# A change to a kernel

A Trainium2 kernel in raw Bass. Each change is traced through the code before it is run; then its result is given, and at the end why.

## The inputs

From the reference program:

~~~python
D_MODEL = 1024
BATCH = 1
SEQ = 2048
DEPTH = 1
CHUNK = 64
Q_BLOCK = 128
MLA_HEADS = 8
MLA_NOPE = 64
MLA_ROPE = 32
MLA_V = 64
MLA_Q_RANK = 256
MLA_KV_RANK = 128
ROPE_THETA = 10000.0
D_MLA = MLA_HEADS * MLA_V
HG_HEADS = 4
HG_DK = 128
HG_DV = 128
D_HG = HG_HEADS * HG_DV
D_MIX = D_MLA + D_HG
IN_SIZES = (MLA_Q_RANK, MLA_KV_RANK, MLA_ROPE, HG_HEADS * HG_DK, HG_HEADS * HG_DV, HG_HEADS * HG_DK, HG_HEADS * HG_DV)
IN_COLS = sum(IN_SIZES)
N_GROUPS = 4
EXPERTS_PER_GROUP = 8
N_EXPERTS = N_GROUPS * EXPERTS_PER_GROUP
TOP_K = 2
D_EXPERT = 512
MOE_BLOCK = 128
RMS_EPS = 1e-6
LN_EPS = 1e-5
ALPHA = (2.0 * DEPTH) ** 0.25
BETA = (8.0 * DEPTH) ** -0.25
kernel_name = "hybrid_mla_hgrn2_hiermoe_deepnorm"
~~~

The reference program's inputs, by name, type and shape:

~~~text
x: float32 [1, 2048, 1024]
positions: int32 [1, 2048]
w_in: float32 [1, 1024, 2464]
q_norm_g: float32 [1, 256]
w_uq: float32 [1, 256, 768]
kv_norm_g: float32 [1, 128]
w_ukv: float32 [1, 128, 1024]
mla_out_g: float32 [1, 512]
hg_lb_logits: float32 [2, 512]
hg_norm_g: float32 [1, 128]
w_out: float32 [1, 1024, 1024]
ln1_g: float32 [1, 1024]
ln1_b: float32 [1, 1024]
w_router_group: float32 [1, 1024, 4]
b_router_group: float32 [1, 4]
w_router_expert: float32 [1, 1024, 32]
b_router_expert: float32 [1, 32]
w1: float32 [1, 32, 1024, 512]
w3: float32 [1, 32, 1024, 512]
w2: float32 [1, 32, 512, 1024]
ln2_g: float32 [1, 1024]
ln2_b: float32 [1, 1024]
~~~

## The kernel

This version passes the check below. Parts that the changes do not touch are left out, as marked.

~~~python
from contextlib import ExitStack
import numpy as np
import concourse.bass as bass
from concourse import mybir
F32 = mybir.dt.float32
I32 = mybir.dt.int32
U32 = mybir.dt.uint32
F32R = mybir.dt.float32r
ALU = mybir.AluOpType
ACT = mybir.ActivationFunctionType
AX = mybir.AxisListType.X
P = 128
SEQ, DM = 2048, 1024
KT = DM // P
Q_RANK, KV_RANK, ROPE = 256, 128, 32
NOPE, VD, HEADS = 64, 64, 8
HG, DK = 4, 128
D_HG = HG * DK
NG, EPG = 4, 8
NE = NG * EPG
DE = 512
NT = SEQ // P
# ... lines 23 to 29 left out
SPAN = 256
NS = SEQ // SPAN
C = 32
NC = SPAN // C
# ... lines 34 to 37 left out
R_EXPERT, R_GROUP, R_BLOCK = 0, NE, 2 * NE
# ... lines 39 to 43 left out
class Hold:
    def __init__(self, op, cell, sem):
        self.op, self.cell, self.sem = op, cell, sem
    def __call__(self, eng, before):
        eng.wait_ge(self.sem, before)
        if self.op == "memset":
            ins = eng.memset(self.cell[:, 0:1], 0.0)
# ... lines 51 to 56 stand in the diff
    s = np.arange(P)
    c["causal"] = ((s[:, None] <= s[None, :]) & (s[:, None] // C == s[None, :] // C)).astype(np.float32)
# ... lines 59 to 98 left out
def phase_0(nc, t, d):
    with ExitStack() as ctx:
        sb = lambda name, shape, dt=F32: ctx.enter_context(nc.sbuf_tensor(name, shape, dt))
        sem = lambda name: ctx.enter_context(nc.semaphore(name))
# ... lines 103 to 163 left out
                step(v.tensor_scalar(t["trig"][:], t["trig"][:], col(C_SIGN), None, ALU.mult))
# ... lines 165 to 171 stand in the diff
        xT = sb("xT", [P, KT, SPAN])
# ... lines 173 to 184 left out
        am = sb("am", [P, 2, HG, P])
# ... lines 186 to 191 stand in the diff
        crs = sb("crs", [P, 2, SPAN])
# ... lines 193 to 195 left out
        x_loaded = sem("x_loaded"); x_turned = sem("x_turned")
# ... lines 197 to 200 left out
        cum = sem("cum"); carry = sem("carry"); gsum_ready = sem("gsum_ready"); gf_ready = sem("gf_ready"); centred = sem("centred")
        ep_ready = sem("ep_ready"); en_ready = sem("en_ready"); scaled = sem("scaled"); init = sem("a_init")
        k_turned = sem("k_turned"); kt_ready = sem("kt_ready"); a_done = sem("a_done"); a_ready = sem("a_ready")
# ... lines 204 to 208 left out
        with nc.Block() as block:
            @block.sync
            def _(sp):
                sp.dma_start(xt[:], xd[0]).then_inc(x_loaded, 16)
                def span(m, last):
                    if not last:
                        sp.wait_ge(x_turned, m * 4 + 4)
# ... lines 216 to 222 stand in the diff
            @block.tensor
            def _(pe):
                def turn_x(m):
                    pe.wait_ge(x_loaded, m * 16 + 16)
# ... lines 227 to 239 left out
                def project_f(step):
                    h, part = divmod(step, 4)
# ... lines 242 to 253 left out
                def span(m, last):
# ... lines 255 to 289 left out
                    else:
# ... lines 291 to 297 stand in the diff
                                            start=(j == lo), stop=(j == hi - 1))
                    ins.then_inc(c_sum, 1)
                    pe.wait_ge(scaled, m * 3 + 3)
# ... lines 301 to 332 left out
                    for c in range(NC):
# ... lines 334 to 343 left out
                        if not last:
                            if c == 0:
                                pe.wait_ge(a_ready, m * 2 + 2)
                            for step in (2 * c, 2 * c + 1) if c < NC - 1 else range(2 * c, 16):
                                project_f(step)
                    pe.wait_ge(osq, m * 2 + 2)
# ... lines 350 to 356 stand in the diff
            def _(act):
                def xT_part(m):
                    for n in range(0, 4, 2):
                        act.wait_ge(x_turned, m * 4 + 1 + n)
# ... lines 361 to 388 stand in the diff
                        b = B[(2 + h) % 4][:, 0:SPAN]
# ... lines 390 to 396 stand in the diff
                        nc.scalar.square(csq[:, n, :], B[b][:, 0:SPAN]).then_inc(c_sq, 1)
# ... lines 398 to 400 left out
                    for i in range(2):
# ... lines 402 to 412 stand in the diff
                        o = OB[i][:].rearrange("p (h n) -> p h n", h=HG)
                        nc.scalar.copy(ot[:, :, i * P:(i + 1) * P], o).then_inc(o_ready, 1)
                        nc.scalar.square(en[:, :, i * P:(i + 1) * P], o).then_inc(osq, 1)
                    for n in range(2):
# ... lines 417 to 423 stand in the diff
            def _(pool):
                nc.gpsimd.memset(state[:, 1], 0.0).then_inc(init, 1)
                nc.gpsimd.memset(lmx[:, :, NC:NC + 1], 0.0).then_inc(init, 1)
            @block.vector
            def _(v):
# ... lines 429 to 434 left out
                def span(m, last):
# ... lines 436 to 438 left out
                    v.reciprocal(gate[:], gate[:]).then_inc(sig_f, 1)
# ... lines 440 to 453 stand in the diff
                    v.wait_ge(carry, m * 2 + 2)
# ... lines 455 to 462 stand in the diff
                    values(1)
# ... lines 464 to 513 left out
                    v.reciprocal(rs[:], rs[:]).then_inc(r_steps, 1)
                    v.wait_ge(r_steps, m * 3 + 1)
                    v.wait_ge(o_ready, m * 2 + 2)
                    v.scalar_tensor_tensor(ot[:], ot[:], t["ghg"][:, 0:1], rs[:], ALU.mult, ALU.mult).then_inc(r_steps, 1)
# ... lines 518 to 528 stand in the diff
FIRST_BANK = [sum(BANKS[:n]) for n in range(len(ITEMS) + 1)]
NI, NBK = len(ITEMS), FIRST_BANK[len(ITEMS)]
def phase_b(nc, t, d):
    with ExitStack() as ctx:
        sb = lambda name, shape, dt=F32: ctx.enter_context(nc.sbuf_tensor(name, shape, dt))
        sem = lambda name: ctx.enter_context(nc.semaphore(name))
        psum = lambda name, n=512: ctx.enter_context(nc.psum_tensor(name, [P, n], F32))
# ... lines 536 to 552 left out
        w_loaded = sem("w_loaded"); folded = sem("folded"); rope_copied = sem("rope_copied")
        prep = sem("prep"); prep_act = sem("prep_act"); prep_dve = sem("prep_dve")
        s_done = sem("s_done"); masked = sem("masked"); mx_part = sem("mx_part"); mx_all = sem("mx_all"); nmx_ready = sem("nmx_ready")
        exp_done = sem("exp_done"); t_done = sem("t_done"); t_dve = sem("t_dve"); t_act = sem("t_act")
        pv_done = sem("pv_done"); rs_ready = sem("rs_ready"); rin_ready = sem("rin_ready"); o_out = sem("o_out")
        wq_d = d["w_uq"].rearrange("g (k p) x c -> g p k x c", p=P)
        wkv_d = d["w_ukv"]
# ... lines 560 to 581 stand in the diff
            def _(pe):
                for c in range(4):
# ... lines 584 to 598 stand in the diff
                        elif kind == "q":
# ... lines 600 to 620 left out
                    def weigh(n, gr):
# ... lines 622 to 625 left out
                        pe.wait_ge(t_dve if u % 2 == 0 else t_act, g * (NBK // 2) + u // 2 + 1)
                        for i in range(min(4, q + 1 - 4 * gr)):
                            kt_ = 4 * gr + i
                            ins = pe.matmul(OB[n % 2][:, 0:VD], prT[:, n % 2, kt_, :], vp[:, kt_, x * VD:(x + 1) * VD],
# ... lines 630 to 638 stand in the diff
                            for j in range(BANKS[n]):
# ... lines 640 to 647 left out
                        for gr in range(4):
                            if gr < turns:
# ... lines 650 to 663 stand in the diff
                        if kind == "k":
                            ins = nc.scalar.copy(kT[0:64, x, c * 512:(c + 1) * 512], b[0:64, :])
# ... lines 666 to 670 left out
                    for n in range(NI + 1):
# ... lines 672 to 681 left out
                        if n >= 1:
                            m = n - 1
                            for gr in range(BANKS[m]):
                                u = FIRST_BANK[m] + gr
                                if u % 2 == 1:
                                    w = min(4, ITEMS[m][1] + 1 - 4 * gr)
                                    act.wait_ge(t_done, g * NBK + u + 1)
                                    if m >= 2:
# ... lines 690 to 699 stand in the diff
                            v.tensor_tensor(qT[64:128, x, c * 512:(c + 1) * 512], S[n % 4][64:128, :],
                                            t["trig"][64:128, c * 512:(c + 1) * 512], ALU.mult).then_inc(prep_dve, 1)
                    for n in range(NI + 2):
# ... lines 703 to 709 stand in the diff
                                v.wait_ge(s_done, g * NBK + u + 1)
# ... lines 711 to 729 left out
                        if n >= 2:
# ... lines 731 to 734 left out
                            v.wait_ge(rs_ready, g * NI + m + 1)
                            v.reciprocal(rin[:, m:m + 1], rsa[:, m:m + 1]).then_inc(rin_ready, 1)
                            v.wait_ge(pv_done, g * NI + m + 1)
# ... lines 738 to 758 stand in the diff
        sd = sb("sd", [P, 2])
        rstd = sb("rstd", [P, 2])
        hT = sb("hT", [P, 2, KT, P])
        A = [psum(f"cA{i}") for i in range(1)]
# ... lines 763 to 770 stand in the diff
        rT = d["rT"].rearrange("(h p) n -> p h n", p=P)
# ... lines 772 to 777 stand in the diff
                step(m, False, False)
            step(STEPS - 1, False, True)
        with nc.Block() as block:
# ... lines 781 to 791 stand in the diff
                        sp.wait_ge(h_ready, m * 2 + 1 + i)
                        sp.dma_start(hd[m, i], hp[:, i]).then_inc(stored[i], 16)
                with sp.Fori(0, STEPS - 1) as m:
                    step(m, False)
                step(STEPS - 1, True)
                for i in range(2):
                    sp.wait_ge(stored[i], 16 * STEPS)
# ... lines 799 to 816 stand in the diff
                    pe.wait_ge(hT_act, n)
                    for half in range(2):
                        for k in range(4):
                            ins = pe.transpose(H[half][:, k * P:(k + 1) * P], hp[:, i, (4 * half + k) * P:(4 * half + k + 1) * P], t["ident"][:])
                        ins.then_inc(h_turned, 1)
# ... lines 822 to 838 stand in the diff
                        route(m * 2 - 1, 1)
                    project(m, 1)
# ... lines 841 to 848 stand in the diff
                logits(NT - 2, 0)
                route(NT - 1, 1)
# ... lines 851 to 859 stand in the diff
                    nc.scalar.copy(hT[:, i, 4:8, :], H[1][:].rearrange("p (k n) -> p k n", k=4)).then_inc(hT_act, 1)
                def attention(m, first):
                    for i in range(2):
# ... lines 863 to 869 stand in the diff
                        act.wait_ge(a_rs, m)
                    nc.scalar.activation(ars[:], ass[:], ACT.Sqrt, scale=1.0 / 512, bias=t["cols"][:, C_REPS:C_REPS + 1]).then_inc(a_root, 1)
                    for i in range(2):
# ... lines 873 to 875 left out
                        nc.scalar.activation(an[:, i, :], ap[:, i, :], ACT.Copy, scale=ars[:, i:i + 1]).then_inc(a_norm, 1)
                def step(m, first, last):
                    for i in range(2):
# ... lines 879 to 885 stand in the diff
# ... lines 886 to 888 left out
# ... lines 889 to 896 stand in the diff
            def _(pool):
                with pool.Fori(0, STEPS) as m:
                    for i in range(2):
                        pool.wait_ge(h_steps, m * 4 + 2 * i + 2)
# ... lines 901 to 907 stand in the diff
                    v.tensor_copy(hT[:, i, 0:4, :], H[0][:].rearrange("p (k n) -> p k n", k=4)).then_inc(hT_dve, 1)
# ... lines 909 to 925 stand in the diff
                        v.wait_ge(mixed, m * 2 + 1 + i)
                        v.wait_ge(x_loaded, m * 16 + 16)
# ... lines 928 to 942 left out
                        v.tensor_scalar(hp[:, i], hp[:, i], mv[:, i, 0:1], rstd[:, i:i + 1], ALU.subtract, ALU.mult).then_inc(h_steps, 1)
                        v.wait_ge(h_steps, m * 4 + 2 * i + 1)
                        v.tensor_tensor(hp[:, i], hp[:, i], g1[:], ALU.mult).then_inc(h_steps, 1)
# ... lines 946 to 956 stand in the diff
                logged(NT - 1)
def phase_d(nc, t, d):
    with ExitStack() as ctx:
        sb = lambda name, shape, dt=F32: ctx.enter_context(nc.sbuf_tensor(name, shape, dt))
        sem = lambda name: ctx.enter_context(nc.semaphore(name))
        rows = sb("d_rows", [P, 2 * NE + P])
        before = sb("d_before", [P, P])
# ... lines 964 to 976 left out
        wt = ctx.enter_context(nc.psum_tensor("dW", [P, 512], F32))
# ... lines 978 to 984 stand in the diff
# ... lines 985 to 1044 left out
                pairs = lambda a, w: a.rearrange("p n k -> p (n k)").unsqueeze(2).broadcast_to([P, NT * 2, w])
                count = lambda w: rows[:, R_BLOCK:R_BLOCK + w].unsqueeze(1).broadcast_to([P, NT * 2, w])
# ... lines 1047 to 1055 left out
                step(v.tensor_scalar(t["last"][:], bend[:, NE - 1:NE], -1.0, None, ALU.add))
# ... lines 1057 to 1063 left out
                step(v.tensor_copy(packed[:], order[:, 3:]))
# ... lines 1065 to 1071 stand in the diff
                act.wait_ge(steps, at["gexp"])
                nc.scalar.activation(gexp[:], gexp[:], ACT.Exp).then_inc(exps, 1)
                act.wait_ge(steps, at["de"])
                nc.scalar.activation(ee[:], de[:], ACT.Exp).then_inc(exps, 1)
            @block.tensor
            def _(pe):
                pe.wait_ge(steps, at["both"])
                b = both[:].rearrange("p n e -> p (n e)")
                pe.matmul(wt[:], before[:], b, start=True, stop=True).then_inc(ranks, 1)
                pe.matmul(al[:], t["ones"][:], b, start=True, stop=True).then_inc(ranks, 1)
# ... lines 1082 to 1088 stand in the diff
                    sp.dma_start(dst[:], d[src]).then_inc(loaded, 16)
def phase_e(nc, t, d):
    with ExitStack() as ctx:
        sb = lambda name, shape, dt=F32: ctx.enter_context(nc.sbuf_tensor(name, shape, dt))
        sem = lambda name: ctx.enter_context(nc.semaphore(name))
        psum = lambda name, n=512: ctx.enter_context(nc.psum_tensor(name, [P, n], F32))
        class Weights:
# ... lines 1096 to 1103 left out
            def words(self, o):
                return self.raw[:, bass.ds((o & 1) * self.k, self.k)]
# ... lines 1106 to 1364 left out
def phase_f(nc, t, d):
    TS = 4
    with ExitStack() as ctx:
        sb = lambda name, shape, dt=F32: ctx.enter_context(nc.sbuf_tensor(name, shape, dt))
        sem = lambda name: ctx.enter_context(nc.semaphore(name))
        g2 = sb("g2", [P, DM]); b2 = sb("b2", [P, DM])
        idx = sb("fidx", [P, TS, 2], U32); gt = sb("fgt", [P, TS, 2])
        yg = sb("yg", [P, TS, 2, DM])
        hs = sb("fhs", [P, TS, DM])
        z = sb("fz", [P, TS, DM])
# ... lines 1375 to 1381 stand in the diff
        M = NT // TS
        def steps(eng, step):
# ... lines 1384 to 1387 left out
        is_first = lambda m: isinstance(m, int) and m == 0
        is_last = lambda m: isinstance(m, int) and m == M - 1
        with nc.Block() as block:
# ... lines 1391 to 1412 left out
            def _(pool):
                hold = Hold("add", t["cell"], held)
# ... lines 1415 to 1441 left out
            def _(act):
                def weigh(m, i):
                    act.wait_ge(gt_ready, m + 1)
                    act.wait_ge(got[i], m * 32 + 32)
                    nc.scalar.activation(yg[:, i, 0], yg[:, i, 0], ACT.Copy, scale=gt[:, i, 0:1]).then_inc(first, 1)
# ... lines 1447 to 1458 stand in the diff
                    for i in range(TS):
                        earlier = i >= 1 or not is_first(m)
# ... lines 1461 to 1473 left out
            def _(v):
                hold = Hold("memset", t["cell"], held_v)
# ... lines 1476 to 1479 left out
                def combine(m, i):
# ... lines 1481 to 1501 left out
                    hold(v, n)
                    v.bn_aggr(mv[:, i], st[:, i]).then_inc(aggr, 1)
# ... lines 1504 to 1514 stand in the diff
                def step(m):
# ... lines 1516 to 1528 left out
def build(nc, d):
    with ExitStack() as ctx:
        t = {}
        def keep(ctx, name, shape, dt=F32):
# ... lines 1533 to 1539 left out
        with ExitStack() as attn:
# ... lines 1541 to 1546 left out
            with ExitStack() as proj:
# ... lines 1548 to 1550 left out
                    keep(proj, name, [P, n])
# ... lines 1552 to 1558 stand in the diff
            phase_b(nc, t, d)
# ... lines 1560 to 1563 left out
        for name, shape, dt in (("gates", [P, NT, 2], F32), ("slots", [P, NT, 2], U32),
                                ("tok", [P, NBP], I32), ("bexp", [P, NBP], I32), ("ords", [P, NBP], I32),
                                ("last", [P, 1], I32), ("idle", [P, 1], I32)):
# ... lines 1567 to 1582 left out
    for name, shape, dt in SCRATCH:
# ... lines 1584 to 1588 left out
~~~

## The check

Each version is built for the chip and then run in the instruction-level simulator with its race detector on. The run must end, and the outputs must be finite and agree with the reference within bounds. A version can fail by a data race, a semaphore race, a deadlock, NaN or inf, wrong values, a read of memory that it has not written, or a refusal by the build. The simulator fills memory that was never written with NaN and refuses most reads of bytes that still belong to an earlier tile.

## Change 1, to the kernel above

~~~diff
--- before.py
+++ after.py
@@ -51,6 +51,9 @@
         else:
             ins = eng.tensor_tensor(self.cell[:, 3:4], self.cell[:, 4:5], self.cell[:, 4:5], ALU.add)
         ins.then_inc(self.sem, 1)
+def since(eng, sem, count):
+    if not isinstance(count, int) or count > 0:
+        eng.wait_ge(sem, count)
 def shape_constants():
     c = {}
     c["ident"] = np.eye(P, dtype=np.float32)
@@ -165,7 +168,10 @@
 def phase_a(nc, t, d):
     with ExitStack() as ctx:
         sb = lambda name, shape, dt=F32: ctx.enter_context(nc.sbuf_tensor(name, shape, dt))
-        sem = lambda name: ctx.enter_context(nc.semaphore(name))
+        sems = []
+        def sem(name):
+            sems.append(nc.alloc_semaphore(name))
+            return sems[-1]
         psum = lambda name: ctx.enter_context(nc.psum_tensor(name, [P, 512], F32))
         wi = t["wi"]
         xt = sb("xt", [P, 2, DM])
@@ -186,6 +192,7 @@
         state = sb("state", [P, 2, HG, P])
         lmx = sb("lmx", [P, HG, NC + 1])
         gsum = sb("gsum", [P, HG, NC])
+        gsum2 = sb("gsum2", [P, HG, NC])
         gf = sb("gf", [P, HG, NC])
         cqr = sb("cqr", [P, 3, SPAN])
         csq = sb("csq", [P, 3, SPAN])
@@ -216,7 +223,8 @@
                         sp.dma_start(xt[:], xd[m + 1]).then_inc(x_loaded, 16)
                     sp.wait_ge(r_steps, m * 3 + 3)
                     sp.dma_start(rT[:, :, bass.ds(m * SPAN, SPAN)], ot[:]).then_inc(stored, 16)
-                with sp.Fori(0, NS - 1) as m:
+                span(0, False)
+                with sp.Fori(1, NS - 1) as m:
                     span(m, False)
                 span(NS - 1, True)
                 sp.wait_ge(stored, 16 * NS)
@@ -291,7 +299,7 @@
                         pe.wait_ge(c_sq, m * 3 + 3)
                         pe.wait_ge(c_raw, m * 3 + 3)
                         pe.wait_ge(kr_ready, m + 1)
-                    pe.wait_ge(o_root, m * 2)
+                    since(pe, o_root, m * 2)
                     for n, (lo, hi) in enumerate(((1, 3), (0, 1))):
                         for j in range(lo, hi):
                             ins = pe.matmul(UB[0][:, n * SPAN:(n + 1) * SPAN], t["ones"][:], csq[:, j, :],
@@ -350,7 +358,8 @@
                     pe.wait_ge(state_ready, m * NC + NC)
                     for n in range(2):
                         pe.matmul(UB[n][:], t["ones"][:], en[:, 2 * n:2 * n + 2, :], start=True, stop=True).then_inc(o_sum, 1)
-                with pe.Fori(0, NS - 1) as m:
+                span(0, False)
+                with pe.Fori(1, NS - 1) as m:
                     span(m, False)
                 span(NS - 1, True)
             @block.scalar
@@ -361,28 +370,28 @@
                         nc.scalar.copy(xT[:, 2 * n:2 * n + 2, :], B[(2 + n) % 4][:].rearrange("p (k n) -> p k n", k=2)).then_inc(xT_act, 1)
                 xT_part(0)
                 def span(m, last):
-                    act.wait_ge(scaled, m * 3)
-                    act.wait_ge(key_ready, m * 4)
-                    act.wait_ge(logf_ready, m * 4)
+                    since(act, scaled, m * 3)
+                    since(act, key_ready, m * 4)
+                    since(act, logf_ready, m * 4)
                     for h in range(HG):
                         act.wait_ge(projected, m * 18 + 2 + h // 2 * 2)
                         nc.scalar.activation(gate[:, h, :], B[2 + h // 2][:, h % 2 * SPAN:(h % 2 + 1) * SPAN], ACT.Exp, scale=-1.0).then_inc(f_exp, 1)
                     act.wait_ge(sig_f, m * 2 + 2)
-                    act.wait_ge(r_steps, m * 3)
+                    since(act, r_steps, m * 3)
                     for h in range(HG):
                         nc.scalar.activation(logf[:, h, :], gate[:, h, :], ACT.Ln, bias=t["lb"][:, h:h + 1],
                                              scale=t["oml"][:, h:h + 1]).then_inc(logf_ready, 1)
-                    act.wait_ge(k_turned, m * 2)
-                    act.wait_ge(a_done, m * 2)
+                    since(act, k_turned, m * 2)
+                    since(act, a_done, m * 2)
                     for h in range(HG):
                         nc.scalar.activation(key[:, h, :], gate[:, h, :], ACT.Identity, bias=t["oml"][:, h:h + 1],
                                              scale=t["noml"][:, h:h + 1]).then_inc(key_ready, 1)
                     act.wait_ge(gsum_ready, m + 1)
                     nc.scalar.activation(gf[:], gsum[:], ACT.Exp).then_inc(gf_ready, 1)
                     act.wait_ge(centred, m + 1)
-                    act.wait_ge(a_done, m * 2)
+                    since(act, a_done, m * 2)
                     nc.scalar.activation(ep[:], logf[:], ACT.Exp).then_inc(ep_ready, 1)
-                    act.wait_ge(o_sum, m * 2)
+                    since(act, o_sum, m * 2)
                     nc.scalar.activation(en[:], logf[:], ACT.Exp, scale=-1.0).then_inc(en_ready, 1)
                     for h in range(HG):
                         act.wait_ge(projected, m * 18 + 11 + h)
@@ -390,7 +399,7 @@
                         nc.scalar.copy(gin[:, h, :], b).then_inc(g_raw, 1)
                         nc.scalar.activation(sig[:, h, :], b, ACT.Exp, scale=-1.0).then_inc(g_exp, 1)
                     act.wait_ge(c_sum, m)
-                    act.wait_ge(c_steps, m * 4)
+                    since(act, c_steps, m * 4)
                     for n, (p, b) in enumerate(((15, 2), (17, 0), (18, 1))):
                         act.wait_ge(projected, m * 18 + p)
                         nc.scalar.copy(cqr[:, n, :], B[b][:, 0:SPAN]).then_inc(c_raw, 1)
@@ -402,11 +411,11 @@
                         act.wait_ge(k_turned, m * 2 + 1 + i)
                         nc.scalar.copy(kt[:, i], B[i][:].rearrange("p (h n) -> p h n", h=HG)).then_inc(kt_ready, 1)
                     act.wait_ge(c_sum, m + 1)
-                    act.wait_ge(c_steps, m * 4)
+                    since(act, c_steps, m * 4)
                     for n, rank in enumerate((Q_RANK, KV_RANK)):
                         nc.scalar.activation(crs[:, n, :], UB[0][:, n * SPAN:(n + 1) * SPAN], ACT.Sqrt, scale=1.0 / rank,
                                              bias=t["cols"][:, C_REPS:C_REPS + 1]).then_inc(c_root, 1)
-                    act.wait_ge(stored, m * 16)
+                    since(act, stored, m * 16)
                     act.wait_ge(scaled, m * 3 + 3)
                     for i in range(2):
                         act.wait_ge(inter_done, m * NC + (i + 1) * NC // 2)
@@ -417,7 +426,8 @@
                         act.wait_ge(o_sum, m * 2 + 1 + n)
                         nc.scalar.activation(rs[:, 2 * n:2 * n + 2, :], UB[n][:].rearrange("p (h n) -> p h n", h=2), ACT.Sqrt,
                                              scale=1.0 / DK, bias=t["cols"][:, C_REPS:C_REPS + 1]).then_inc(o_root, 1)
-                with act.Fori(0, NS - 1) as m:
+                span(0, False)
+                with act.Fori(1, NS - 1) as m:
                     span(m, False)
                 span(NS - 1, True)
             @block.gpsimd
@@ -440,14 +450,14 @@
                     def values(i):
                         v.wait_ge(projected, m * 18 + 5 + i)
                         if i == 0:
-                            v.wait_ge(inter_done, m * NC)
+                            since(v, inter_done, m * NC)
                         v.tensor_copy(vt[:, i, :], B[i][:]).then_inc(v_ready, 1)
                     values(0)
                     v.wait_ge(logf_ready, m * 4 + 4)
                     flat = logf[:].rearrange("p h n -> p (h n)")
                     v.tensor_tensor_scan(flat, t["restart"][:], flat, 0.0, ALU.mult, ALU.add).then_inc(cum, 1)
                     v.tensor_copy(lmx[:, :, 0:1], lmx[:, :, NC:NC + 1]).then_inc(carry, 1)
-                    v.wait_ge(cum, m + 1)
+                    v.wait_ge(cum, m * 2 + 1)
                     v.wait_ge(carry, m * 2 + 1)
                     b4 = logf[:].rearrange("p h (c s) -> p h c s", s=C)
                     v.tensor_tensor(lmx[:, :, 1:NC + 1], b4[:, :, :, C - 1], b4[:, :, :, C // 2 - 1], ALU.subtract).then_inc(carry, 1)
@@ -455,8 +465,8 @@
                     v.wait_ge(gf_ready, m)
                     v.tensor_tensor(gsum[:], b4[:, :, :, C // 2 - 1], lmx[:, :, 0:NC], ALU.add).then_inc(gsum_ready, 1)
                     v.wait_ge(gsum_ready, m + 1)
-                    v.tensor_copy(gsum2[:], b4[:, :, :, C // 2 - 1]).then_inc(mid_ready, 1)
-                    v.wait_ge(mid_ready, m + 1)
+                    v.tensor_copy(gsum2[:], b4[:, :, :, C // 2 - 1]).then_inc(cum, 1)
+                    v.wait_ge(cum, m * 2 + 2)
                     bc = logf[:].rearrange("p h (c s) -> p (h c) s", s=C)
                     mid = gsum2[:].rearrange("p h c -> p (h c)").unsqueeze(2).broadcast_to([P, HG * NC, C])
                     v.tensor_tensor(bc, bc, mid, ALU.subtract).then_inc(centred, 1)
@@ -518,11 +528,11 @@
                     v.wait_ge(r_steps, m * 3 + 2)
                     v.wait_ge(silu, m * 3 + 3)
                     v.tensor_tensor(ot[:], ot[:], gin[:], ALU.mult).then_inc(r_steps, 1)
-                gsum2 = sb("gsum2", [P, HG, NC])
-                mid_ready = sem("mid_ready")
-                with v.Fori(0, NS - 1) as m:
+                span(0, False)
+                with v.Fori(1, NS - 1) as m:
                     span(m, False)
                 span(NS - 1, True)
+        nc.clear_and_free_semaphores(sems)
 QT_ORDER = [q for i in range(NT // 2) for q in (i, NT - 1 - i)]
 ITEMS = [(x, q) for x in range(2) for q in QT_ORDER]
 BANKS = [(q + 4) // 4 for _, q in ITEMS]
@@ -560,22 +570,24 @@
         PREP = [("k", x, c) for x in range(2) for c in range(4)] + [("q", x, c) for x in range(2) for c in range(4)] + \
                [("v", 0, c) for c in range(4)]
         NP = len(PREP)
+        def pairs(eng, pair):
+            pair(0)
+            with eng.Fori(1, HEADS // 2) as g:
+                pair(g)
         with nc.Block() as block:
             @block.sync
             def _(sp):
                 def weights(g):
                     if not isinstance(g, int) or g > 0:
-                        sp.wait_ge(prep, g * NP)
+                        since(sp, prep, g * NP)
                     sp.dma_start(wq[:], wq_d[g]).then_inc(w_loaded, 16)
                     sp.dma_start(wk[:], wkv_d[g, 0]).then_inc(w_loaded, 16)
                     sp.dma_start(wv[:], wkv_d[g, 1]).then_inc(w_loaded, 16)
                 weights(0)
-                w = d["w_out"][0].rearrange("(k p) n -> p k n", p=P)
-                for dst, src in ((t["ga"][:], d["mla_out_g"]), (t["wo"][:, 0:4], w[:, 0:4]), (t["wo"][:, 4:8], w[:, 4:8]),
-                                 (t["wr"][:], d["w_router"].rearrange("(k p) n -> p k n", p=P)),
-                                 (t["rb"][:], d["b_router"].broadcast_to([P, NG + NE])),
-                                 (t["g1"][:], d["ln1_g"].broadcast_to([P, DM])), (t["b1"][:], d["ln1_b"].broadcast_to([P, DM]))):
-                    sp.dma_start(dst, src).then_inc(t["c_loaded"], 16)
+                for name, src in (("ga", d["mla_out_g"]), ("wr", d["w_router"].rearrange("(k p) n -> p k n", p=P)),
+                                  ("rb", d["b_router"].broadcast_to([P, NG + NE])), ("g1", d["ln1_g"].broadcast_to([P, DM])),
+                                  ("b1", d["ln1_b"].broadcast_to([P, DM]))):
+                    sp.dma_start(t[name][:], src).then_inc(t["c_loaded"], 16)
                 with sp.Fori(1, HEADS // 2) as g:
                     weights(g)
             @block.tensor
@@ -584,15 +596,15 @@
                     ins = pe.matmul(S[c][64:128, :], t["fold"][0:64, 64:128], t["krp"][0:64, c * 512:(c + 1) * 512],
                                     start=True, stop=True, tile_position=(0, 64))
                     ins.then_inc(folded, 1)
-                with pe.Fori(0, HEADS // 2) as g:
+                def pair(g):
                     pe.wait_ge(w_loaded, g * 48 + 48)
-                    pe.wait_ge(exp_done, g * NBK)
+                    since(pe, exp_done, g * NBK)
                     pe.wait_ge(rope_copied, 8)
                     for n, (kind, x, c) in enumerate(PREP):
                         if n >= 4:
                             pe.wait_ge(prep_act, g * NP + n - 3)
-                        if n >= 8:
-                            pe.wait_ge(prep_dve, g * 8 + min(n - 4 - 8 + 1, 8)) if n >= 12 else None
+                        if n >= 12:
+                            pe.wait_ge(prep_dve, g * 8 + min(n - 4 - 8 + 1, 8))
                         b = S[n % 4]
                         if kind == "k":
                             ins = pe.matmul(b[0:64, :], wk[:, x, :], t["ckvn"][:, c * 512:(c + 1) * 512], start=True, stop=True)
@@ -630,9 +642,9 @@
                                             start=(kt_ == 0), stop=(kt_ == q))
                         if gr == BANKS[n] - 1:
                             ins.then_inc(pv_done, 1)
-                    pe.wait_ge(o_out, g * NI)
-                    pe.wait_ge(t_dve, g * (NBK // 2))
-                    pe.wait_ge(t_act, g * (NBK // 2))
+                    since(pe, o_out, g * NI)
+                    since(pe, t_dve, g * (NBK // 2))
+                    since(pe, t_act, g * (NBK // 2))
                     for n in range(NI + 2):
                         if n < NI:
                             x, q = ITEMS[n]
@@ -650,14 +662,15 @@
                                 turn(n - 1, gr)
                             if gr < weighs:
                                 weigh(n - 2, gr)
+                pairs(pe, pair)
             @block.scalar
             def _(act):
                 for c in range(4):
                     act.wait_ge(folded, c + 1)
                     for x in range(2):
                         nc.scalar.copy(kT[64:128, x, c * 512:(c + 1) * 512], S[c][64:128, :]).then_inc(rope_copied, 1)
-                with act.Fori(0, HEADS // 2) as g:
-                    act.wait_ge(pv_done, g * NI)
+                def pair(g):
+                    since(act, pv_done, g * NI)
                     for n, (kind, x, c) in enumerate(PREP):
                         act.wait_ge(prep, g * NP + n + 1)
                         b = S[n % 4]
@@ -690,10 +703,11 @@
                                         act.wait_ge(pv_done, g * NI + m - 1)
                                     nc.scalar.copy(prT[:, m % 2, 4 * gr:4 * gr + w, :],
                                                    TB[1][:, 0:w * P].rearrange("p (i c) -> p i c", i=w)).then_inc(t_act, 1)
+                pairs(act, pair)
             @block.vector
             def _(v):
-                with v.Fori(0, HEADS // 2) as g:
-                    v.wait_ge(pv_done, g * NI)
+                def pair(g):
+                    since(v, pv_done, g * NI)
                     for n, (kind, x, c) in enumerate(PREP):
                         if kind == "q":
                             v.wait_ge(prep, g * NP + n + 1)
@@ -703,7 +717,7 @@
                         if n < NI:
                             x, q = ITEMS[n]
                             nb = BANKS[n]
-                            v.wait_ge(exp_done, g * NBK)
+                            since(v, exp_done, g * NBK)
                             for j in range(nb):
                                 u = FIRST_BANK[n] + j
                                 w = min(512, (q + 1) * P - j * 512)
@@ -738,21 +752,23 @@
                             v.wait_ge(rin_ready, g * NI + m + 1)
                             v.tensor_scalar(t["ao"][:, q, bass.ds(g * (2 * VD) + x * VD, VD)], OB[m % 2][:, 0:VD],
                                             rin[:, m:m + 1], None, ALU.mult).then_inc(o_out, 1)
+                pairs(v, pair)
 def phase_c(nc, t, d):
     with ExitStack() as ctx:
         sb = lambda name, shape, dt=F32: ctx.enter_context(nc.sbuf_tensor(name, shape, dt))
         sem = lambda name: ctx.enter_context(nc.semaphore(name))
         psum = lambda name, n=512: ctx.enter_context(nc.psum_tensor(name, [P, n], F32))
-        wo, wr, rb, ga, g1, b1 = (t[n] for n in ("wo", "wr", "rb", "ga", "g1", "b1"))
+        wr, rb, ga, g1, b1 = (t[n] for n in ("wr", "rb", "ga", "g1", "b1"))
         c_loaded = t["c_loaded"]
+        wh = sb("wo_hi", [P, KT, DM], F32R); wl = sb("wo_lo", [P, KT, DM], F32R)
         rts = sb("rts", [P, 4, 2 * P])
+        rh = sb("rts_hi", [P, 2, 4, P], F32R); rl = sb("rts_lo", [P, 2, 4, P], F32R)
         xs = sb("xs", [P, 2, DM])
         ap = sb("ap", [P, 2, 512])
-        asq = sb("asq", [P, 2, 512])
         ass = sb("ass", [P, 2])
         ars = sb("ars", [P, 2])
         an = sb("an", [P, 2, 512])
-        anT = sb("anT", [P, 2, 4, P])
+        ah = sb("anT_hi", [P, 2, 4, P], F32R); al = sb("anT_lo", [P, 2, 4, P], F32R)
         hp = sb("hp", [P, 2, DM])
         st = sb("st", [P, 2, 2, 6])
         mv = sb("mv", [P, 2, 2])
@@ -763,8 +779,8 @@
         M = [psum(f"cM{i}") for i in range(4)]
         H = [psum(f"cH{i}") for i in range(2)]
         L = psum("cL")
-        scaled = sem("wo_scaled"); r_loaded = sem("r_loaded"); x_loaded = sem("xc_loaded")
-        a_picked = sem("a_picked"); a_sum = sem("a_sum"); a_root = sem("a_root"); a_rs = sem("a_rs"); a_norm = sem("a_norm"); a_turned = sem("a_turned"); anT_ready = sem("anT_ready")
+        r_loaded = sem("r_loaded"); x_loaded = sem("xc_loaded")
+        a_picked = sem("a_picked"); a_sum = sem("a_sum"); a_root = sem("a_root"); a_rs = sem("a_rs"); a_norm = sem("a_norm"); a_turned = sem("a_turned"); ah_ready = sem("ah_ready"); al_ready = sem("al_ready"); rh_ready = sem("rh_ready"); rl_ready = sem("rl_ready"); wh_ready = sem("wh_ready"); wl_ready = sem("wl_ready")
         mixed = sem("mixed"); res = sem("res"); stats = sem("stats"); aggr = sem("aggr"); root = sem("root"); rstd_ready = sem("rstd_ready")
         normed = sem("normed"); h_steps = sem("h_steps"); h_ready = sem("h_ready"); stored = [sem("h_stored0"), sem("h_stored1")]
         h_turned = sem("h_turned"); hT_dve = sem("hT_dve"); hT_act = sem("hT_act"); l_done = sem("l_done"); l_ready = sem("l_ready")
@@ -772,6 +788,11 @@
         xd = d["x"][0].rearrange("(s i p) n -> s p i n", p=P, i=2)
         hd = d["h"].rearrange("(s i p) n -> s i p n", p=P, i=2)
         STEPS = NT // 2
+        held = sem("hold_c")
+        W_ORDER = (4, 5, 6, 7, 0, 1, 2, 3)
+        w_loaded = [sem(f"wo_loaded{i}") for i in range(4)]
+        def words(n):
+            return hp[:, n % 4] if n % 4 < 2 else hT[:, n % 4 - 2].rearrange("p k n -> p (k n)")
         def steps(eng, step):
             step(0, True, False)
             with eng.Fori(1, STEPS - 1) as m:
@@ -781,11 +802,16 @@
             @block.sync
             def _(sp):
                 sp.dma_start(rts[:], rT[:, :, 0:2 * P]).then_inc(r_loaded, 16)
+                w = d["w_out"][0].rearrange("(k p) n -> p k n", p=P)
+                for n, k in enumerate(W_ORDER):
+                    if n >= 4:
+                        sp.wait_ge(wl_ready, n - 3)
+                    sp.dma_start(words(n), w[:, k]).then_inc(w_loaded[n % 4], 16)
                 sp.dma_start(xs[:], xd[0]).then_inc(x_loaded, 16)
                 def step(m, last):
                     for i in range(2):
                         if i == 1 and not last:
-                            sp.wait_ge(mixed, m * 2 + 2)
+                            sp.wait_ge(rl_ready, m * 2 + 2)
                             sp.dma_start(rts[:], rT[:, :, bass.ds((m + 1) * 2 * P, 2 * P)]).then_inc(r_loaded, 16)
                             sp.wait_ge(res, m * 4 + 4)
                             sp.dma_start(xs[:], xd[m + 1]).then_inc(x_loaded, 16)
@@ -799,18 +825,32 @@
             @block.tensor
             def _(pe):
                 def project(m, i):
-                    pe.wait_ge(anT_ready, m * 2 + i + 1)
                     if i > 0 or not isinstance(m, int) or m > 0:
                         pe.wait_ge(res, m * 4 + 2 * i - 2)
-                    for part in range(2):
-                        if part == 1:
-                            pe.wait_ge(r_loaded, m * 16 + 16)
+                    for part in (1, 0):
+                        if i == 0 and isinstance(m, int) and m == 0:
+                            pe.wait_ge(wl_ready, 8 - 4 * part)
+                        hi, lo = (ah, al) if part == 0 else (rh, rl)
+                        pe.wait_ge(ah_ready if part == 0 else rh_ready, m * 2 + i + 1)
+                        pe.wait_ge(al_ready if part == 0 else rl_ready, m * 2 + i + 1)
                         for half in range(2):
+                            at = slice(half * 512, (half + 1) * 512)
                             for k in range(4):
-                                lhs = anT[:, i, k, :] if part == 0 else rts[:, k, i * P:(i + 1) * P]
-                                ins = pe.matmul(M[2 * i + half][:], lhs, wo[:, 4 * part + k, half * 512:(half + 1) * 512],
-                                                start=(part == 0 and k == 0), stop=(part == 1 and k == 3))
+                                w = wh[:, 4 * part + k, at], wl[:, 4 * part + k, at]
+                                for n, (x, y) in enumerate(((hi, w[0]), (lo, w[0]), (hi, w[1]))):
+                                    ins = pe.matmul(M[2 * i + half][:], x[:, i, k, :], y, start=(part == 1 and k == 0 and n == 0),
+                                                    stop=(part == 0 and k == 3 and n == 2))
+                        if part == 1 and i == 0:
+                            turn_a(m, 1)
                     ins.then_inc(mixed, 1)
+                def turn_a(m, i):
+                    pe.wait_ge(a_norm, m * 2 + i + 1)
+                    if i > 0 or not isinstance(m, int) or m > 0:
+                        pe.wait_ge(ah_ready, m * 2 + i)
+                        pe.wait_ge(al_ready, m * 2 + i)
+                    for k in range(4):
+                        ins = pe.transpose(A[0][:, k * P:(k + 1) * P], an[:, i, k * P:(k + 1) * P], t["ident"][:])
+                    ins.then_inc(a_turned, 1)
                 def route(n, i):
                     pe.wait_ge(h_ready, n + 1)
                     pe.wait_ge(hT_dve, n)
@@ -822,17 +862,12 @@
                 def logits(n, i):
                     pe.wait_ge(hT_dve, n + 1)
                     pe.wait_ge(hT_act, n + 1)
-                    pe.wait_ge(l_ready, n)
+                    pe.wait_ge(l_ready, n + 1)
                     for k in range(KT):
                         ins = pe.matmul(L[:, 0:NG + NE], hT[:, i, k, :], wr[:, k, :], start=(k == 0), stop=(k == KT - 1))
                     ins.then_inc(l_done, 1)
                 def step(m, first):
-                    for i in range(2):
-                        pe.wait_ge(a_norm, m * 2 + i + 1)
-                        pe.wait_ge(anT_ready, m * 2 + i)
-                        for k in range(4):
-                            ins = pe.transpose(A[0][:, k * P:(k + 1) * P], an[:, i, k * P:(k + 1) * P], t["ident"][:])
-                        ins.then_inc(a_turned, 1)
+                    turn_a(m, 0)
                     project(m, 0)
                     if not first:
                         logits(m * 2 - 2, 0)
@@ -841,8 +876,7 @@
                     if not first:
                         logits(m * 2 - 1, 1)
                     route(m * 2, 0)
-                pe.wait_ge(c_loaded, 7 * 16)
-                pe.wait_ge(scaled, 4)
+                pe.wait_ge(c_loaded, 5 * 16)
                 step(0, True)
                 with pe.Fori(1, STEPS) as m:
                     step(m, False)
@@ -851,9 +885,12 @@
                 logits(NT - 1, 1)
             @block.scalar
             def _(act):
-                act.wait_ge(c_loaded, 7 * 16)
-                for k in range(4):
-                    nc.scalar.activation(wo[:, k], wo[:, k], ACT.Identity, scale=ga[:, k:k + 1]).then_inc(scaled, 1)
+                act.wait_ge(c_loaded, 5 * 16)
+                def split_r(m, i):
+                    act.wait_ge(r_loaded, m * 16 + 16)
+                    if not isinstance(m, int) or m > 0:
+                        act.wait_ge(mixed, m * 2 + i - 1)
+                    nc.scalar.copy(rh[:, i], rts[:, :, i * P:(i + 1) * P]).then_inc(rh_ready, 1)
                 def turned(n, i):
                     act.wait_ge(h_turned, 2 * n + 2)
                     act.wait_ge(l_done, n)
@@ -863,7 +900,7 @@
                         if not first or i > 0:
                             act.wait_ge(a_sum, m * 2 + i)
                         act.wait_ge(a_picked, m + 1)
-                        nc.scalar.activation(asq[:, i, :], ap[:, i, :], ACT.Square,
+                        nc.scalar.activation(an[:, i, :], ap[:, i, :], ACT.Square,
                                              accum_out=ass[:, i:i + 1]).then_inc(a_sum, 1)
                     act.wait_ge(a_sum, m * 2 + 2)
                     if not first:
@@ -879,7 +916,7 @@
                         act.wait_ge(a_turned, m * 2 + 1 + i)
                         if not first:
                             act.wait_ge(mixed, m * 2 + i - 1)
-                        nc.scalar.copy(anT[:, i], A[0][:].rearrange("p (k n) -> p k n", k=4)).then_inc(anT_ready, 1)
+                        nc.scalar.copy(ah[:, i], A[0][:].rearrange("p (k n) -> p k n", k=4)).then_inc(ah_ready, 1)
                     if not last:
                         attention(m + 1, False)
                     for i in range(2):
@@ -889,8 +926,18 @@
                         nc.scalar.activation(sd[:, i:i + 1], mv[:, i, 1:2], ACT.Sqrt, bias=t["cols"][:, C_LEPS:C_LEPS + 1]).then_inc(root, 1)
                         if i == 0 and not first:
                             turned(m * 2 - 1, 1)
+                        if not last:
+                            split_r(m + 1, i)
                     turned(m * 2, 0)
+                split_r(0, 0)
+                split_r(0, 1)
                 attention(0, True)
+                for n, k in enumerate(W_ORDER):
+                    act.wait_ge(w_loaded[n % 4], n // 4 * 16 + 16)
+                    if k < 4:
+                        nc.scalar.activation(wh[:, k], words(n), ACT.Copy, scale=ga[:, k:k + 1]).then_inc(wh_ready, 1)
+                    else:
+                        nc.scalar.copy(wh[:, k], words(n)).then_inc(wh_ready, 1)
                 steps(act, step)
                 turned(NT - 1, 1)
             @block.gpsimd
@@ -901,7 +948,7 @@
                         nc.gpsimd.tensor_tensor(hp[:, i], hp[:, i], b1[:], ALU.add).then_inc(h_ready, 1)
             @block.vector
             def _(v):
-                hold = Hold("memset", t["cell"], sem("hold_c"))
+                hold = Hold("memset", t["cell"], held)
                 def turned(n, i):
                     v.wait_ge(h_turned, 2 * n + 1)
                     v.wait_ge(l_done, n)
@@ -909,17 +956,26 @@
                 def logged(n):
                     v.wait_ge(l_done, n + 1)
                     v.tensor_tensor(t["lg"][:, bass.ds(n, 1), :], L[:, 0:NG + NE].unsqueeze(1), rb[:].unsqueeze(1), ALU.add).then_inc(l_ready, 1)
-                v.wait_ge(c_loaded, 7 * 16)
+                v.wait_ge(c_loaded, 5 * 16)
                 def pick(m):
                     if not isinstance(m, int) or m > 0:
                         v.wait_ge(a_norm, m * 2)
                     v.tensor_scalar(ap[:], t["ao"][:, bass.ds(m * 2, 2), :], 1.0, None, ALU.mult).then_inc(a_picked, 1)
+                def split_r(m, i):
+                    v.wait_ge(rh_ready, m * 2 + i + 1)
+                    v.tensor_tensor(rl[:, i], rts[:, :, i * P:(i + 1) * P], rh[:, i].bitcast(F32), ALU.subtract).then_inc(rl_ready, 1)
+                def split_a(m, i):
+                    v.wait_ge(ah_ready, m * 2 + i + 1)
+                    v.tensor_tensor(al[:, i], A[0][:].rearrange("p (k n) -> p k n", k=4), ah[:, i].bitcast(F32),
+                                    ALU.subtract).then_inc(al_ready, 1)
                 def invert(m):
                     v.wait_ge(a_root, m + 1)
                     v.reciprocal(ars[:], ars[:]).then_inc(a_rs, 1)
                 def step(m, first, last):
                     if not last:
                         pick(m + 1)
+                    split_a(m, 0)
+                    split_a(m, 1)
                     if not last:
                         invert(m + 1)
                     for i in range(2):
@@ -946,11 +1002,24 @@
                         if i == 0 and not first:
                             logged(m * 2 - 2)
                             turned(m * 2 - 1, 1)
+                        if not last:
+                            split_r(m + 1, i)
                     if not first:
                         logged(m * 2 - 1)
                     turned(m * 2, 0)
+                v.wait_ge(c_loaded, 5 * 16)
+                v.memset(t["cell"][:, 1:2], 0.0).then_inc(l_ready, 1)
                 pick(0)
+                split_r(0, 0)
+                split_r(0, 1)
                 invert(0)
+                for n, k in enumerate(W_ORDER):
+                    v.wait_ge(wh_ready, n + 1)
+                    if k < 4:
+                        v.scalar_tensor_tensor(wl[:, k], words(n), ga[:, k:k + 1], wh[:, k].bitcast(F32),
+                                               ALU.mult, ALU.subtract).then_inc(wl_ready, 1)
+                    else:
+                        v.tensor_tensor(wl[:, k], words(n), wh[:, k].bitcast(F32), ALU.subtract).then_inc(wl_ready, 1)
                 steps(v, step)
                 logged(NT - 2)
                 turned(NT - 1, 1)
@@ -978,7 +1047,7 @@
         al = ctx.enter_context(nc.psum_tensor("dA", [P, 512], F32))
         tk = ctx.enter_context(nc.psum_tensor("dT", [P, 512], F32))
         loaded = sem("d_loaded"); steps = sem("dve_d_steps"); exps = sem("d_exps"); ranks = sem("d_ranks")
-        placed = sem("placed"); at = {}
+        at = {}
         with nc.Block() as block:
             @block.vector
             def _(v):
@@ -1065,7 +1134,7 @@
                 for back in (2, 1, 0):
                     step(v.scalar_tensor_tensor(packed[:], packed[:], float(FIELD), order[:, back:back + NBP - 1], ALU.mult, ALU.add))
                 step(v.tensor_copy(t["ords"][:, 0:NBP - 1], packed[:]))
-                v.wait_ge(placed, 1)
+                v.wait_ge(ranks, 3)
                 step(v.tensor_copy(t["tok"][:], tk[:, 0:NBP]))
             @block.scalar
             def _(act):
@@ -1082,7 +1151,7 @@
                 pe.wait_ge(steps, at["at_blk"])
                 for n in range(2 * NT):
                     ins = pe.matmul(tk[:, 0:NBP], at_row[:, n], at_blk[:, n], start=(n == 0), stop=(n == 2 * NT - 1))
-                ins.then_inc(placed, 1)
+                ins.then_inc(ranks, 1)
             @block.sync
             def _(sp):
                 for dst, src in ((rows, "rows"), (before, "before"), (restart, "restart_tiles"), (token, "token")):
@@ -1375,7 +1444,7 @@
         st = sb("fst", [P, TS, 2, 6]); mv = sb("fmv", [P, TS, 2]); sd = sb("fsd", [P, TS]); rstd = sb("frstd", [P, TS]); nmr = sb("fnmr", [P, TS])
         loaded = sem("f_loaded"); idx_ready = sem("f_idx"); gt_ready = sem("f_gt"); got = [sem(f"f_got{i}") for i in range(TS)]
         h_loaded = [sem(f"f_h{i}") for i in range(TS)]; first = sem("f_first"); second = sem("f_second"); stats = sem("f_stats"); aggr = sem("f_aggr")
-        root = sem("f_root"); rst = sem("f_rst"); nm = sem("f_nm"); normed = sem("f_normed"); scaled = sem("f_scaled"); done = sem("f_done"); stored = [sem(f"f_stored{i}") for i in range(TS)]
+        root = sem("f_root"); factored = sem("f_factored"); normed = sem("f_normed"); scaled = sem("f_scaled"); done = sem("f_done"); stored = [sem(f"f_stored{i}") for i in range(TS)]
         held = sem("hold_f"); held_v = sem("hold_fv")
         hd = d["h"].rearrange("(m i p) n -> m i p n", i=TS, p=P)
         od = d["out"][0].rearrange("(m i p) n -> m i p n", i=TS, p=P)
@@ -1447,12 +1516,10 @@
                 def take_root(m, i):
                     j = i % TS
                     act.wait_ge(aggr, m * TS + i + 1)
-                    if not is_first(m):
-                        act.wait_ge(rst, m * TS + i + 1 - TS)
                     nc.scalar.activation(sd[:, j:j + 1], mv[:, j, 1:2], ACT.Sqrt, bias=t["cols"][:, C_LEPS:C_LEPS + 1]).then_inc(root, 1)
                 def norm(m, i):
                     j = i % TS
-                    act.wait_ge(nm, m * TS + i + 1)
+                    act.wait_ge(factored, (m * TS + i) * 2 + 2)
                     nc.scalar.activation(z[:, j], z[:, j], ACT.Identity, scale=rstd[:, j:j + 1],
                                          bias=nmr[:, j:j + 1]).then_inc(normed, 1)
                 def step(m):
@@ -1504,11 +1571,9 @@
                 def factors(m, i):
                     n, j = m * TS + i, i % TS
                     v.wait_ge(root, n + 1)
-                    if not is_first(m):
-                        v.wait_ge(normed, n + 1 - TS)
-                    v.reciprocal(rstd[:, j:j + 1], sd[:, j:j + 1]).then_inc(rst, 1)
-                    v.wait_ge(rst, n + 1)
-                    v.scalar_tensor_tensor(nmr[:, j:j + 1], mv[:, j, 0:1], -1.0, rstd[:, j:j + 1], ALU.mult, ALU.mult).then_inc(nm, 1)
+                    v.reciprocal(rstd[:, j:j + 1], sd[:, j:j + 1]).then_inc(factored, 1)
+                    v.wait_ge(factored, n * 2 + 1)
+                    v.scalar_tensor_tensor(nmr[:, j:j + 1], mv[:, j, 0:1], -1.0, rstd[:, j:j + 1], ALU.mult, ALU.mult).then_inc(factored, 1)
                 def gain(m, i):
                     v.wait_ge(normed, m * TS + i + 1)
                     v.tensor_tensor(z[:, i % TS], z[:, i % TS], g2[:], ALU.mult).then_inc(scaled, 1)
@@ -1552,7 +1617,7 @@
                 phase_0(nc, t, d)
                 phase_a(nc, t, d)
             keep(attn, "ao", [P, NT, HEADS * VD])
-            for name, shape in (("wo", [P, KT, DM]), ("wr", [P, KT, NG + NE]), ("rb", [P, NG + NE]), ("ga", [P, 4]),
+            for name, shape in (("wr", [P, KT, NG + NE]), ("rb", [P, NG + NE]), ("ga", [P, 4]),
                                 ("g1", [P, DM]), ("b1", [P, DM])):
                 keep(attn, name, shape)
             t["c_loaded"] = attn.enter_context(nc.semaphore("c_loaded"))
~~~

### Trace

1. Hunks in order.
- `since` skips waits whose count is a plain zero.
- Phase A: semaphores come from `nc.alloc_semaphore` and are cleared after the block. `gsum2` moves up, `mid_ready` folds into `cum`, and span 0 is peeled on four engines.
- Phase B: pair 0 is peeled, and the `wo` loads leave (`c_loaded` goes from 7 to 5 DMAs).
- Phase C: `wo` becomes `wh`/`wl` in F32R, filled through `hp`/`hT`. `rts` splits into `rh`/`rl` and `anT` into `ah`/`al`. `asq` becomes `an`, the part order is reversed, and `l_ready` starts at 1.
- Phase D: `placed` folds into `ranks`.
- Phase F: `rst` and `nm` become `factored`, and two waits are gone.
- Build: `wo` is no longer kept.

2. `since`: does it drop a wait that matters? For m=0 every count it sees is `m * k` = 0, which is already met. In the loops m is a register value and `not isinstance(count, int)` keeps the wait. The final span passes an int above zero, so its waits stay too. Nothing lost.

3. Peeling: does a call with int 0 followed by `Fori(1, NS - 1)` and `span(NS - 1, True)` cover all 8 spans? 0, 1..6, 7: yes, on sync, PE, ACT and DVE alike. In B, `pairs` gives 0 and 1..3. Sync has `weights(0)` and then 1..3. Each count is a formula in m or g or, like `rope_copied` 8, a constant, so values do not move.

4. `cum`: span m has the scan (2m+1) and the `gsum2` copy (2m+2), both on DVE. `v.wait_ge(cum, m * 2 + 1)` for m=0 needs 1, which only the scan can give, as the copy stands behind that wait. `m * 2 + 2` precedes the read of `mid`. For m=6 the values are 13 and 14. A reader of `cum` in the omitted lines 464-513 would matter, but none is printed. `gsum2` now exists before the calls.

5. The clear of phase A's semaphores stands after `nc.Block` ends and before phase B. Sync's last wait is `stored` at 16*NS, so no DMA increment is outstanding. Whether the clear is fenced from the next block is the builder's matter and is not printed.

6. Phase B: `if n >= 12` replaces a test nested in `n >= 8` that did nothing at 8..11, so it is equivalent. The `c_loaded` list has five DMAs and all three C waits say `5 * 16`, the full total, so partial completions cannot meet them.

7. Phase C weights. Sync loads n=0..3 into hp0, hp1, hT0, hT1; n=4 waits `wl_ready` ≥ 1. `wl` n=0 waits for `wh_ready` 1, so both readers of hp0 are finished. `w_loaded[n % 4]` gets 16, then 32, and the second DMA starts only after ACT has passed the first wait. n=7 waits for 4, the reader of n=3. `words(n)` is [P,1024] either way, matching `w[:, k]`. First other write of `hp`: DVE after `mixed` ≥ 1, which PE gives only after `wl_ready` 8. `hT` is written only after later transposes. Closed.

8. Start-up cycle? ACT: `split_r(0,0)` and `(0,1)` need `r_loaded` 16, the first DMA. `attention(0)` needs `a_picked` 1. DVE picks, splits, then inverts on `a_root`. Both then run the weights. PE's `turn_a(0,0)` needs `a_norm` 1. `project(0,0)` part 1 waits for `wl_ready` 8-4=4, and W_ORDER's first four are rows 4..7, exactly those read. Part 0 waits for 8. It proceeds.

9. PSUM A[0] has one bank and three engines. `turn_a(m,0)`; ACT copies to `ah[:,0]` on `a_turned` 2m+1; DVE subtracts on `ah_ready` 2m+1; `turn_a(m,1)` waits for `ah_ready` and `al_ready` 2m+1. For m=3 these are 7, 7, 7. The next `turn_a(m+1,0)` waits for 2m+2 of both. No two engines meet in the bank, which the PSUM page of the Trainium skill would call a collision.

10. The split operands. ACT overwrites `ah[:,i]` after `mixed` 2m+i-1: for m=3, i=0 it is 5, i.e. project(2,0), its last reader. `al` follows through `ah_ready`. `split_r(m+1,i)` waits for `mixed` 2m+1+i, i.e. project(m,i), and DVE's `rl` follows `rh_ready`. `rts` reloads on `rl_ready` 2m+2, after both readers of both halves.

11. Does DVE hang in `split_r(m+1,0)` inside the i=0 half? It needs ACT's `rh`, which needs the `rts` DMA. Sync issues that after `h_ready` 2m+1 and the i=0 store, before its `res` 4m+4 wait. `h_ready` 2m+1 comes from Pool after DVE's `h_steps` of i=0. ACT reaches it after `turned(2m-1,1)`, which needs PE's `route(2m-1,1)`, and that stands before `project(m,1)`. No cycle. `split_a(m,1)` at the step's head needs `turn_a(m,1)`, which is after part 1 of `project(m,0)`. That part needs `res` 4m-2 and `rl_ready` 2m+1, both from the previous step.

12. Accumulation: `start` at part 1, k=0, n=0 and `stop` at part 0, k=3, n=2, per bank M[2i+half]. The transposes between go to A[0], another bank, so they clear nothing there. `part == 0` uses rows 0..3 with `ah`/`al`, as before. hi*hi + lo*hi + hi*lo drops only lo*lo, so the values stay close. Operands are F32R on both sides and produced by compute writes. `bitcast(F32)` gives the rounded hi. Each DVE op has at most one PSUM input.

13. `an` as scratch of Square: `attention(m+1)` starts after ACT has waited for `a_turned` 2m+2, so PE has read both halves. The norm rewrites it after `a_sum` 2m+2 of its own m. Fine.

14. `l_ready`: the memset gives 1 and `logged(n)` gives n+2. `logits(n)` waits for n+1, so logits(0) passes and logits(5) needs logged(4). For n=2m-1 it needs 2m, which logged(2m-2) in DVE's i=0 half gives. At the tail, logits(14) needs 15, from logged(13) in the last step. The memset's column 1 is not Hold's column.

15. D: `ranks` runs 1, 2, 3 on PE in order, and `v.wait_ge(ranks, 3)` needs the last matmul. F: `factored` is 2n+1 then 2n+2, and both users match. The dropped guard on `sd[j]`: ACT's norm of the previous round waited for both factors of j. The dropped guard on `rstd[j]`: DVE's `gain` of that round waited for `normed`. Both hold if the omitted lines of `step` keep each tile's norm and gain before the next round's factors. The lag would have to reach four tiles to break it.

16. Space: C's own buffers are now 64 KiB for `wh`/`wl`, 20 for `rts` and the four halves, 8 `xs`, 8 `ap`/`an`, 8 `hp`, 8 `hT`, about 116 KiB. `ao` adds 32 and the kept rows about 9. The other tensors kept through C are in omitted lines; a plausible 40-odd KiB leaves room under 208, but the total cannot be formed.

17. No fault is found in the printed lines. The riskiest new access is the weight staging through `hp`/`hT`, closed by `sp.wait_ge(wl_ready, n - 3)` and PE's `pe.wait_ge(wl_ready, 8 - 4 * part)`. Residual doubts are SBUF space, the semaphore clear, and phase F's hidden step order. The forecast is a pass.

Verdict before the run: it passes the check (chance of passing: 75 in 100).

### Result

The version failed with a semaphore race.

~~~text
SemaphoreRace: SP (I-1910) increments semaphore 105:w_loaded from 0 to 16 but is not ordered after Pool (I-1906), which cleared it: on hardware the increment may land before that and be discarded.
~~~

## Trying a fix

The message says that Pool (I-1906) clears semaphore 105 and that SP (I-1910) then raises it from 0 to 16 as `w_loaded` with nothing ordering the two. Phase A now ends in `nc.clear_and_free_semaphores(sems)`, the line the change added, likely the source of I-1906. It also frees the numbers, so phase B's `w_loaded` takes 105. `weights(0)` on SP starts with g = 0, skips its wait and issues `wq` with +16 at once. The end of phase A's block comes before the clear, so it cannot order SP after it. Step 5 left this open. The repair must make every engine wait for Pool's clear before phase B: one barrier right after it covers all reused numbers, where a wait on SP would cover one. No other printed phase clears this way.

~~~diff
--- before.py
+++ after.py
@@ -534,4 +534,5 @@
                 span(NS - 1, True)
         nc.clear_and_free_semaphores(sems)
+        nc.all_engine_barrier()
 QT_ORDER = [q for i in range(NT // 2) for q in (i, NT - 1 - i)]
 ITEMS = [(x, q) for x in range(2) for q in QT_ORDER]
~~~

With the barrier, SP cannot reach the `wq` DMA until Pool has passed its clear, and the same holds for every other engine and every reused semaphore. It changes no count in any phase and takes no SBUF. The risks are that the builder's barrier does not cover the clear, and that the run stopped at I-1910, so faults in phases B to F may still be hidden, above all the new phase C order. Chance of passing: 82 in 100.

The patched version passed the check.

The run confirms that order after Pool's clear was all the check missed; the patched version was not run on a chip. The patch cures the fault and keeps the single clear. It gives up any overlap of the other engines' entry to phase B with the clear. One phrase of the cause is false: "a wait on SP would cover one". Such a wait would order every number that SP raises after it, and another engine's increments only where they in turn wait on SP.

## Why change 1 failed

The rule is in the message: an increment must be ordered after the clear of its semaphore. The Trainium skill's "Trainium Architecture — The Big Picture" supplies the ground: engines run in parallel and synchronize only through semaphores.

Before the change, phase A took its semaphores through `ctx.enter_context(nc.semaphore(name))`, and that version passed. What the exit of that context emits is not printed, and no explicit clear is printed there.

A chip can be harmed: with 16 lost, `pe.wait_ge(w_loaded, g * 48 + 48)` sees at most 32 in pair 0 and PE hangs (not run).

The trace in hindsight. Step 5 went wrong. It reached the right line, then stopped at "Whether the clear is fenced from the next block is the builder's matter and is not printed". It checked only whether an old increment of phase A was still outstanding, and did not check whether a new increment of the next owner could arrive before the clear.

The printed code showed the danger: the freed ids are available to phase B, and no printed barrier stood between the clear and `phase_b(nc, t, d)`. Step 3 named `weights(0)`, but did not note that the older guard inside `weights` lets that call issue its DMAs at once. Step 17 kept the clear only as a residual doubt and forecast a pass.

Step 6 miscounts, without effect on the result: phase C has four waits on `c_loaded`, two of them on DVE, and all say `5 * 16`.

The recounted numbers of steps 4, 7, 10 and 14 agree with the code. The patched version passed with all those lines unchanged, so the run contradicts none of them, and the SBUF total that step 16 could not form did fit.

To carry over. Where a change clears and frees semaphores between phases, look for a barrier or waits that order every increment of a reused id after the clear, and check first the increments that no wait guards, on every engine of the next phase.
